# A change to a kernel

A Trainium2 kernel in raw Bass. Each change is traced through the code before it is run; then its result is given, and at the end why.

## The inputs

From the reference program:

~~~python
D_MODEL = 2048
BATCH = 1
SEQ = 256
DEPTH = 1
CHUNK = 64
Q_BLOCK = 128
D_PLE = 256
EPS = 1e-6
POOL_WIDTH = D_MODEL // 2
POOL_WINDOWS = (2, 4, 8, 16)
POOL_GROUPS = len(POOL_WINDOWS)
POOL_GROUP_WIDTH = POOL_WIDTH // POOL_GROUPS
V_HEAD = 128
MLA_HEADS = (D_MODEL // 2) // V_HEAD
MLA_WIDTH = MLA_HEADS * V_HEAD
QK_NOPE = 128
QK_ROPE = 64
QK_HEAD = QK_NOPE + QK_ROPE
Q_LORA = 512
KV_LORA = 512
ROPE_THETA = 10000.0
MIX_WIDTH = POOL_WIDTH + MLA_WIDTH
IN_COLS = POOL_WIDTH + Q_LORA + KV_LORA + QK_ROPE
PEER_HEADS = 8
PEER_NKEYS = 128
PEER_EXPERTS = PEER_NKEYS * PEER_NKEYS
PEER_DKEY = 256
PEER_HALF = PEER_DKEY // 2
PEER_TOPK = 16
PEER_TOK_BLOCK = 128
N_ATT_HEADS = 8
HEAD_DIM = 128
ATT_WIDTH = N_ATT_HEADS * HEAD_DIM
MOBA_BLOCK = 256
MOBA_TOPK = 3
Q_CHUNK = 128
N_SGU_GROUPS = 8
SGU_GROUP_DIM = 128
SGU_WIDTH = N_SGU_GROUPS * SGU_GROUP_DIM
SGU_CHUNK = 128
IN_WIDTH = 4 * ATT_WIDTH + 3 * SGU_WIDTH + 2 * D_MODEL
NEG_INF = -1e30
def setup_inputs(seed=0):
    out = dict(first_inputs(seed))
    for name, value in second_inputs(seed + 1).items():
        if name != "x":
            out[name + "_2"] = value
    return out
def setup_inputs(seed=0):
    import zlib
    import numpy as np
    out = dict(_drawn_inputs(seed))
    spreads = {}
    factors = {'mix_norm_gain': 3.028,
     'q_lat_gain': 8.0,
     'kv_lat_gain': 6.671,
     'q_norm_gain': 8.0,
     'k_norm_gain': 7.377,
     'ple_norm_gain': 193.078,
     'norm_g_2': 8.0,
     'q_norm_g_2': 34.932,
     'k_norm_g_2': 90.876,
     'sgu_norm_g_2': 24.292,
     'b_spatial_2': 9.861,
     'ffn_norm_gain': 4.114}
    for name, (base, spread) in spreads.items():
        noise = np.random.default_rng([zlib.crc32(name.encode()), seed]).standard_normal(out[name].shape)
        drawn = base * np.exp(spread * noise) if base else spread * noise
        out[name] = __import__('jax').numpy.asarray(drawn.astype(out[name].dtype))
    for name, factor in factors.items():
        out[name] = (out[name] * factor).astype(out[name].dtype)
    return out
~~~

## The kernel

This version passes the check below. Parts that the changes do not touch are left out, as marked.

~~~python
from contextlib import ExitStack
import numpy as np
import concourse.bass as bass
from concourse import mybir
F32, F32R = mybir.dt.float32, mybir.dt.float32r
I32, U32 = mybir.dt.int32, mybir.dt.uint32
ALU, ACT = mybir.AluOpType, mybir.ActivationFunctionType
AX = mybir.AxisListType.X
S = 256
NT = 2
D = 2048
DK = 16
EPS = 1e-6
POOL_W, POOL_WINDOWS = 1024, (2, 4, 8, 16)
NH, QN, QR, LORA = 8, 128, 64, 512
QH = QN + QR
CHUNK = 64
NKEYS = 128
AW = 1024
CW = 2048
NC = 512
RAW = 4
SPL = 2
GR = 8
UNITS = 16
LAG = 2
DIAGS = 8
TAIL = UNITS - LAG
ROW_ORDER = [(kind, unit, j) for p in range(UNITS) for j in range(16) for kind, unit in (("u", p + LAG), ("v", p)) if unit < UNITS]
ROW_AT = {what: n for n, what in enumerate(ROW_ORDER)}
EARLY = 2
SCHEDULE = (["d", "", "", "d", "", "", "", "d", "", "d", "", "s", "s"],
            ["dr", "r", "dr", "r", "r", "dr", "r", "dr", "r", "r", "sr", "r", "s"],
            ["dr", "r", "dr", "r", "r", "dr", "r", "dr", "r", "r", "sr", "r", "s"],
            ["p"] + ["r"] * 12)
NEG = -1e30
Z_W = D + QR
RSTD = 0
KEYS = 41
C_IN, C_ROPE, C_POOL, C_UQ, C_UKV, C_OUT, C_KEYS, C_PQ, C_PROJ, C_GATE, C_IN2, C_MERGE, C_OUT2, CHUNKS = (
    0, 16, 17, 18, 21, 25, 41, 42, 58, 60, 76, 132, 180, 196)
B_IN, B_ROPE, B_UQ, B_UKV, B_POOL, B_OUT, B_PQ, B_PROJ, B_GATE, B_IN2, B_MERGE, B_OUT2 = (
    0, 4, 5, 8, 12, 16, 20, 24, 28, 32, 46, 62)
E_MIX, E_FFN, E_PLE, E_NORM2, E_MERGED = range(5)
COLS, _at = {}, 0
for _n, _w in (("mix", 16), ("ffn", 16), ("ple", 16), ("norm2", 16), ("pool_scale", 8), ("q_lat", 4), ("kv_lat", 4),
               ("b_spatial", 8), ("q_nope", 1), ("k_nope", 1)):
    COLS[_n] = _at
    _at += _w
N_COLS = _at
ROWS, _at = {}, 0
for _n, _w in (("q_norm", QH), ("k_norm", QH), ("q_norm2", 128), ("k_norm2", 128), ("sgu", 128), ("inv_freq", 32),
               ("iota", 16)):
    ROWS[_n] = _at
    _at += _w
N_ROWS = _at
GAINS = {E_MIX: COLS["mix"], E_FFN: COLS["ffn"], E_PLE: COLS["ple"], E_NORM2: COLS["norm2"], E_MERGED: None}
SIGNALS = (
    "hi_done", "lo_done", "used", "evac0", "evac1", "consts",
    "turned", "turned_hi", "turned_lo", "squared", "mean_ok", "root_ok", "rstd_ok", "angle_ok", "sin_ok",
    "lat_T", "lat_hi", "lat_lo", "lat_sq", "lat_mean", "lat_root",
    "pool_mm", "pool_hi", "pool_lo", "ypool_mm", "ypool_hi", "ypool_lo",
    "head_sq", "head_mean", "head_root", "heads_ok", "head_T", "head_put_v", "head_put_a",
    "score_mm", "score_masked", "score_max", "score_exp", "prob_ok", "prob_T", "prob_put_v", "prob_put_a",
    "pv_mm", "pv_hi", "pv_lo",
    "proj_mm", "query_T", "query_hi", "query_lo", "query_mm", "query_out", "pT_hi", "pT_lo", "chosen", "early_used",
    "idx1_ok", "u_used", "v_used", "tail_used", "gate_in", "gate_exp", "act_ok", "w_ok", "diag_ok", "peer_in", "emb_ok",
    "grp_sq", "grp_mean", "grp_root", "grp_ok", "silu_a", "head2_T", "head2_put_v", "head2_put_a",
    "score2_mm", "score2_masked", "score2_max", "score2_exp", "prob2_ok", "prob2_T", "prob2_put_v", "prob2_put_a",
    "pv2_mm", "pv2_out", "att_T", "att_hi", "att_lo", "ws_ok",
    "gelu_ok", "sgu_sq", "sgu_ok", "silu_b", "sgu_mm", "sgu_out", "sgu_gated", "sgu_T", "sgu_hi", "sgu_lo",
    "merged_ok", "v_step",
    "load_x", "load_cols", "load_rows", "load_pos", "load_pool_op", "load_p", "load_ffn", "load_ws", "load_out",
)
def build(nc, x, cols, rows, positions, ffn_gain, pool_op, p_t, w_spatial_t, weights, expert_u, expert_v, out):
    with ExitStack() as ctx:
        def sb(name, shape, dt=F32):
            return ctx.enter_context(nc.sbuf_tensor(name, shape, dt))
        def placed():
            return -(-nc.sbuf_base // 32) * 32
        def over(name, base, at, shape, dt=F32R):
            return nc.alloc_sbuf_tensor_at(name, [128] + shape, dt, offset=base + 4 * at)
        sem = {n: ctx.enter_context(nc.semaphore(n)) for n in SIGNALS}
        landed = [ctx.enter_context(nc.semaphore(f"landed{r}")) for r in range(RAW)]
        row_in = [ctx.enter_context(nc.semaphore(f"row_in{r}")) for r in range(GR)]
        early_in = [ctx.enter_context(nc.semaphore(f"early_in{r}")) for r in range(2)]
        raw = sb("raw", [128, RAW, CW])
        whi = sb("whi", [128, SPL, CW], F32R)
        wlo = sb("wlo", [128, SPL, CW], F32R)
        xT_at = placed()
        xT = sb("xT", [128, 2, DK * S], F32R)
        h = sb("h", [128, NT, D])
        W_at = placed()
        W = sb("W", [128, 20736])
        colv = sb("colv", [128, N_COLS])
        rowv = sb("rowv", [128, N_ROWS])
        ident = sb("ident", [128, 128])
        mask = sb("mask", [128, 2, 256])
        tmp = sb("tmp", [128, 1024])
        pos = sb("pos", [128, NT], I32)
        trig = sb("trig", [128, 2, NT, 32])
# ... lines 102 to 105 left out
        ps = ctx.enter_context(nc.psum_tensor("ps", [128, 8, 512], F32))
        def w(at, *shape):
            n = int(np.prod(shape))
            v = W[:, at:at + n]
            if len(shape) == 2:
                v = v.rearrange("p (a b) -> p a b", a=shape[0])
            elif len(shape) == 3:
                v = v.rearrange("p (a b c) -> p a b c", a=shape[0], b=shape[1])
            return v
        def row(name, n):
            return rowv[:, ROWS[name]:ROWS[name] + n]
        def heads(ap, n):
            return ap.rearrange("p (h d) -> p h d", h=n)
        def per_head(ap, n, d):
            return ap.unsqueeze(2).broadcast_to([128, n, d])
        def per_dim(ap, n, d):
            return ap.unsqueeze(1).broadcast_to([128, n, d])
        def two(ap, g):
            return ap[:, 2 * g:2 * g + 2, :].rearrange("p k s -> p (k s)")
        xh = xT[:, 0, :].rearrange("p (k s) -> p k s", k=DK)
        xl = xT[:, 1, :].rearrange("p (k s) -> p k s", k=DK)
        POOL_OP = w(15488, 2, 4, 256)
# ... lines 128 to 137 left out
        KH, KL = over("KH", W_at, 16384, [CW]), over("KL", W_at, 18432, [CW])
# ... lines 139 to 154 left out
        B = w(0, NT, 7 * AW)
# ... lines 156 to 162 left out
        def part2(t, s, n=1):
            return B[:, t, s * AW:(s + n) * AW]
        o2 = [part2(0, 0), part2(1, 0)]
        def split_into(c):
            return (KH[:, :], KL[:, :]) if c == C_KEYS else (whi[:, c % SPL, :], wlo[:, c % SPL, :])
        def banks_of(b):
            return 2 * (b % 2)
        def evac_of(b):
            return sem[f"evac{b % 2}"], b // 2 + 1
        class Topk:
            def __init__(self, nh, at):
                self.nh = nh
                def piece(size, *shape):
                    nonlocal at
                    at += nh * size
                    v = tmp[:, at - nh * size:at]
                    if len(shape) == 2:
                        return v.rearrange("p (h a b) -> p h a b", a=shape[0], b=shape[1])
                    return v.rearrange("p (h a) -> p h a", h=nh)
                self.cand = piece(256, 16, 16)
                self.best, best_u, self.best_f = (piece(32, 2, 16) for _ in range(3))
# ... lines 184 to 191 left out
        def sync_program(sp):
            for t in range(NT):
                sp.dma_start(h[:, t, :], x[t * 128:(t + 1) * 128, :]).then_inc(sem["load_x"], 16)
            for c in range(CHUNKS):
                if c >= RAW:
                    sp.wait_ge(sem["used"], c - RAW + 1)
                sp.dma_start(raw[:, c % RAW, :], weights[c]).then_inc(landed[c % RAW], 16)
        def gpsimd_program(g):
            g.memset(tmp[:, 0:128], 1.0).then_inc(sem["consts"], 1)
            g.wait_ge(sem["consts"], 1)
            g.affine_select(out=ident[:, :], in_=tmp[:, 0:128], compare_op=ALU.is_equal, fill=0.0, base=0,
                            pattern=[[-1, 128]], channel_multiplier=1).then_inc(sem["consts"], 1)
            g.memset(mask[:, :, :], 0.0).then_inc(sem["consts"], 1)
            g.wait_ge(sem["consts"], 3)
            g.memset(mask[0:CHUNK, 0, 128 + CHUNK:256], NEG).then_inc(sem["consts"], 1)
            g.affine_select(out=mask[:, 1, 128:256], in_=mask[:, 1, 128:256], compare_op=ALU.is_ge, fill=NEG, base=0,
                            pattern=[[-1, 128]], channel_multiplier=1).then_inc(sem["consts"], 1)
            def gather(dst, table, t, c, signal):
                g.indirect_dma_start(dst, None, table[:, :],
                                     bass.IndirectOffsetOnAxis(idx[:, t, c:c + 1], 0)).then_inc(signal, 16)
            for r in range(EARLY * 16):
                g.wait_ge(sem["chosen"], 1)
                if r >= 2:
                    g.wait_ge(sem["early_used"], r - 1)
                gather(early[r % 2], expert_u, 0, r, early_in[r % 2])
            g.wait_ge(sem["early_used"], EARLY * 16)
            g.wait_ge(sem["pT_lo"], 1)
            g.wait_ge(sem["query_out"], 8)
            g.wait_ge(evac_of(B_PROJ + 3)[0], evac_of(B_PROJ + 3)[1])
            g.wait_ge(evac_of(B_PROJ + 2)[0], evac_of(B_PROJ + 2)[1])
            g.wait_ge(sem["chosen"], 4)
            for n, (kind, unit, j) in enumerate(ROW_ORDER):
                if n >= GR:
                    kind0, unit0, j0 = ROW_ORDER[n - GR]
                    if kind0 == "u":
                        g.wait_ge(sem["u_used"], 16 * (unit0 - LAG) + j0 + 1)
                    else:
                        g.wait_ge(sem["v_used"], 16 * unit0 + j0 + 1)
                        if unit0 >= TAIL:
                            g.wait_ge(sem["tail_used"], 16 * (unit0 - TAIL) + j0 + 1)
                if kind == "u" and unit >= NH and j == 0:
                    g.wait_ge(sem["idx1_ok"], unit - NH + 1)
                t, c = unit // NH, 16 * (unit % NH) + j
                gather(slots[n % GR], expert_u if kind == "u" else expert_v, t, c, row_in[n % GR])
            g.wait_ge(sem["load_ws"], 16)
            g.affine_select(out=heads(wsT, 8), in_=heads(wsT, 8), compare_op=ALU.is_ge, fill=0.0, base=0,
                            pattern=[[0, 8], [1, 128]], channel_multiplier=-1).then_inc(sem["ws_ok"], 1)
        def tensor_program(pe):
            def matmul3(o, a, b, start, stop):
                pe.matmul(o, a[0], b[0], start=start, stop=False)
                pe.matmul(o, a[0], b[1], start=False, stop=False)
                return pe.matmul(o, a[1], b[0], start=False, stop=stop)
            def block_step(b, c, qn, n_q, q0=0, cols_n=NC, lhs=None):
                lh, ll = lhs or (xh, xl)
                if qn == 0 and b >= 2:
                    pe.wait_ge(evac_of(b - 2)[0], evac_of(b - 2)[1])
                pe.wait_ge(sem["lo_done"], c + 1)
                hi, lo = whi[:, c % SPL, :], wlo[:, c % SPL, :]
                nk = 4 if cols_n == NC else DK
                for k in range(nk):
                    for t in range(NT):
                        s = slice(t * 128, (t + 1) * 128)
                        cs = slice(k * cols_n, (k + 1) * cols_n)
                        ks = q0 + qn * 4 + k
                        m = matmul3(ps[:, banks_of(b) + t, 0:cols_n], (lh[:, ks, s], ll[:, ks, s]), (hi[:, cs], lo[:, cs]),
                                    start=(qn == 0 and k == 0), stop=(qn == n_q - 1 and k == nk - 1))
                m.then_inc(sem["used"], 1)
            def block(b, c, n_q, **kw):
                for qn in range(n_q):
                    block_step(b, c + qn, qn, n_q, **kw)
            def turn(bank, src, g, signal):
                for k in range(2):
                    for t in range(NT):
                        m = pe.transpose(ps[:, bank, (2 * k + t) * 128:(2 * k + t + 1) * 128], src(t, 2 * g + k), ident[:, :])
                m.then_inc(signal, 1)
            def h_of(t, k):
                return h[:, t, k * 128:(k + 1) * 128]
            def entry(e, part, src=h_of):
                for g in (2 * part, 2 * part + 1):
                    if g >= 4:
                        pe.wait_ge(sem["turned_lo"], 8 * e + g - 3)
                    turn(4 + g % 4, src, g, sem["turned"])
            def entry_ready(e, part):
                pe.wait_ge(sem["turned_lo"], 8 * e + 2 * part + 2)
            pe.wait_ge(sem["consts"], 2)
            pe.wait_ge(sem["load_x"], 32)
            entry(E_MIX, 0)
            entry(E_MIX, 1)
            entry_ready(E_MIX, 0)
            block_step(B_IN, 0, 0, 4)
            entry(E_MIX, 2)
            entry_ready(E_MIX, 1)
            block_step(B_IN, 1, 1, 4)
            entry(E_MIX, 3)
            entry_ready(E_MIX, 2)
            block_step(B_IN, 2, 2, 4)
            entry_ready(E_MIX, 3)
            block_step(B_IN, 3, 3, 4)
            for n in range(1, 4):
                block(B_IN + n, C_IN + 4 * n, 4)
            block(B_ROPE, C_ROPE, 1, cols_n=QR)
            pe.wait_ge(sem["squared"], 2)
            pe.wait_ge(evac_of(B_IN + 3)[0], evac_of(B_IN + 3)[1])
            pe.wait_ge(evac_of(B_IN + 2)[0], evac_of(B_IN + 2)[1])
            for g in range(4):
                turn(4 + g, lambda t, k: z[:, t, POOL_W + k * 128:POOL_W + (k + 1) * 128], g, sem["lat_T"])
            pe.wait_ge(sem["load_pool_op"], 16)
            for k in range(8):
# ... lines 300 to 307 left out
            pe.wait_ge(sem["pool_lo"], 8)
            pe.wait_ge(sem["lo_done"], C_POOL + 1)
            phi, plo = whi[:, C_POOL % SPL, :], wlo[:, C_POOL % SPL, :]
            for k in range(8):
                b = 4 + k % 4
# ... lines 313 to 320 left out
            pe.wait_ge(sem["ypool_lo"], 8)
            pe.transpose(ps[:, 4, 0:128], ident[:, :], ident[:, :]).then_inc(sem["used"], 1)
            for n in range(3):
                block(B_UQ + n, C_UQ + n, 1, q0=8)
            for n in range(4):
                block(B_UKV + n, C_UKV + n, 1, q0=12)
            def pool_step(i):
                block_step(B_POOL + i // 2, C_OUT + i, i % 2, 2)
# ... lines 329 to 343 left out
            for t in range(NT):
                keys, qs = (t + 1) * 128, slice(t * 128, (t + 1) * 128)
                for g in range(4):
                    b, n = 6 + g % 2, 4 * t + g
                    if n >= 2:
                        pe.wait_ge(sem["score_masked"], n - 1)
                    for j in range(2):
                        k = 4 * (g // 2) + g % 2 + 2 * j
                        o = ps[:, b, j * keys:(j + 1) * keys]
                        pe.matmul(o, qT[:, k * S:(k + 1) * S][:, qs], kT[:, k * S:k * S + keys], start=True, stop=False)
                        r = slice(64 * (k % 2), 64 * (k % 2) + 64)
                        at = (k // 2) * S
                        m = pe.matmul(o, qrT[r, at:at + S][:, qs], krT[r, at:at + keys], start=False, stop=True)
                    m.then_inc(sem["score_mm"], 1)
                    if g % 2:
# ... lines 359 to 383 left out
            for n in range(4):
                block_step(B_OUT + n, C_OUT + 8 + 2 * n, 0, 2, q0=8)
                if n:
                    pe.wait_ge(evac_of(B_OUT + n - 1)[0], evac_of(B_OUT + n - 1)[1])
                    entry(E_FFN, n - 1)
                block_step(B_OUT + n, C_OUT + 9 + 2 * n, 1, 2, q0=8)
            pe.wait_ge(sem["lo_done"], C_KEYS + 1)
            pe.wait_ge(sem["turned_lo"], 8 * E_FFN + 5)
            pe.transpose(ps[:, 4, 0:128], ident[:, :], ident[:, :]).then_inc(sem["used"], 1)
            def query_step(i):
                if i == 0:
                    entry_ready(E_FFN, 0)
                if i < 3:
                    entry_ready(E_FFN, i)
                if i == 3:
                    entry_ready(E_FFN, 3)
                block_step(B_PQ + i // 4, C_PQ + i, i % 4, 4)
                if i == 1:
                    pe.wait_ge(evac_of(B_OUT + 3)[0], evac_of(B_OUT + 3)[1])
                    entry(E_FFN, 3)
            def query_turn(n):
                pe.wait_ge(evac_of(B_PQ + n)[0], evac_of(B_PQ + n)[1])
                if n == 0:
                    pe.wait_ge(sem["squared"], 4)
                else:
                    pe.wait_ge(sem["query_lo"], 2 * n)
                for g in range(2):
                    turn(4 + g, lambda t, k: qb[:, t, k * 128:(k + 1) * 128], g, sem["query_T"])
            def query_scores(n):
                pe.wait_ge(sem["query_lo"], 2 * n + 2)
                for t in range(NT):
                    if n:
                        pe.wait_ge(sem["query_out"], 2 * n - 1 + t)
                    for k in range(4):
                        s = slice(t * 128, (t + 1) * 128)
                        c = slice((4 * n + k) * 128, (4 * n + k + 1) * 128)
                        m = matmul3(ps[:, 6 + t, k * 128:(k + 1) * 128], (qh[:, k, s], ql[:, k, s]), (KH[:, c], KL[:, c]), start=True, stop=True)
                    m.then_inc(sem["query_mm"], 1)
# ... lines 422 to 431 left out
            for c in range(2):
                pe.wait_ge(sem["lo_done"], C_PROJ + c + 1)
                hi, lo = whi[:, (C_PROJ + c) % SPL, :], wlo[:, (C_PROJ + c) % SPL, :]
                for n in range(2):
                    b = B_PROJ + 2 * c + n
                    pe.wait_ge(evac_of(b - 2)[0], evac_of(b - 2)[1])
                    for t in range(NT):
                        for k in range(2):
                            cs = slice((n * 2 + k) * NC, (n * 2 + k + 1) * NC)
                            m = matmul3(ps[:, banks_of(b) + t, :], (pTh[:, k, t * 128:(t + 1) * 128], pTl[:, k, t * 128:(t + 1) * 128]),
                                        (hi[:, cs], lo[:, cs]), start=(k == 0), stop=(k == 1))
                    m.then_inc(sem["proj_mm"] if n == 0 else sem["used"], 1)
            pe.wait_ge(sem["query_out"], 8)
            pe.wait_ge(sem["query_lo"], 8)
# ... lines 446 to 475 left out
            def in2_step(i):
                if i < 4:
                    entry_ready(E_NORM2, i)
                block_step(B_IN2 + i // 4, C_IN2 + i, i % 4, 4)
                if i == 1:
                    pe.wait_ge(sem["emb_ok"], 4)
                    entry(E_NORM2, 3)
# ... lines 483 to 561 left out
                    b = 6 + g
                    if t:
                        pe.wait_ge(sem["sgu_out"], 4 * (g + 1))
                    else:
                        pe.wait_ge(sem["att_lo"], 3 + g)
                    for j in range(4):
                        k = 4 * g + j
                        m = pe.matmul(ps[:, b, j * 128:(j + 1) * 128], wsT[:, k * 128:(k + 1) * 128], part2(t, 5)[:, k * 128:(k + 1) * 128],
                                      start=True, stop=True)
                    m.then_inc(sem["sgu_mm"], 1)
                    merge_step(0, i)
                    i += 1
            pe.wait_ge(sem["sgu_gated"], 2)
            for g in range(4):
                turn(4 + g, lambda t, k: part2(t, 4)[:, k * 128:(k + 1) * 128], g, sem["sgu_T"])
            for i in range(8, 12):
                merge_step(0, i)
            for n in range(1, 4):
                for i in range(12):
                    merge_step(n, i)
                    if n == 3 and i == 10:
                        pe.wait_ge(sem["merged_ok"], 2)
                        pe.wait_ge(sem["sgu_lo"], 4)
                        entry(E_MERGED, 0, lambda t, k: merged[:, t, k * 128:(k + 1) * 128])
                    if n == 3 and i == 11:
                        pe.wait_ge(sem["merged_ok"], 6)
                        entry(E_MERGED, 1, lambda t, k: merged[:, t, k * 128:(k + 1) * 128])
                        entry(E_MERGED, 2, lambda t, k: merged[:, t, k * 128:(k + 1) * 128])
            for n in range(4):
                for qn in range(4):
                    if n == 0:
                        entry_ready(E_MERGED, qn)
                    block_step(B_OUT2 + n, C_OUT2 + 4 * n + qn, qn, 4)
                    if n == 0 and qn == 1:
                        pe.wait_ge(sem["merged_ok"], 8)
                        entry(E_MERGED, 3, lambda t, k: merged[:, t, k * 128:(k + 1) * 128])
        def scalar_program(a):
            def load(name, dst, src):
                a.dma_start(dst, src).then_inc(sem["load_" + name], 16)
            def split(c):
                a.wait_ge(landed[c % RAW], 16 * (c // RAW + 1))
                if c >= SPL and c != C_KEYS:
                    a.wait_ge(sem["used"], c - SPL + 1)
                a.activation(split_into(c)[0], raw[:, c % RAW, :], ACT.Copy).then_inc(sem["hi_done"], 1)
            def entry(e, part, used):
                a.wait_ge(sem["used"], used)
                for g in (2 * part, 2 * part + 1):
                    bank = ps[:, 4 + g % 4, :]
                    a.wait_ge(sem["turned"], 8 * e + g + 1)
                    if GAINS[e] is None:
                        a.activation(two(xh, g), bank, ACT.Copy).then_inc(sem["turned_hi"], 1)
                        continue
                    for k in range(2):
                        kk = GAINS[e] + 2 * g + k
                        m = a.activation(xh[:, 2 * g + k, :], bank[:, k * S:(k + 1) * S], ACT.Copy, scale=colv[:, kk:kk + 1])
                    m.then_inc(sem["turned_hi"], 1)
            def square_rows(e, t):
                if t == 0:
                    a.wait_ge(sem["turned_lo"], 8 * e + 8)
                if t:
                    a.wait_ge(sem["squared"], 2 * e + 1)
                a.activation(junk, h[:, t, :], ACT.Square, accum_out=st[:, RSTD + t:RSTD + t + 1]).then_inc(sem["squared"], 1)
            def root(n_mean, ap, mean, done):
                a.wait_ge(sem[mean], n_mean)
                a.activation(ap, ap, ACT.Sqrt).then_inc(sem[done], 1)
            load("cols", colv[:, :], cols)
            load("rows", rowv[:, :], rows.broadcast_to([128, N_ROWS]))
            load("pos", pos[:, :], positions)
            load("pool_op", W[:, 15488:15488 + 2048], pool_op)
            a.wait_ge(sem["load_cols"], 16)
            entry(E_MIX, 0, 0)
            split(0)
            entry(E_MIX, 1, 0)
            split(1)
            entry(E_MIX, 2, 0)
            split(2)
            entry(E_MIX, 3, 0)
            square_rows(E_MIX, 0)
            split(3)
            square_rows(E_MIX, 1)
            split(4)
            root(1, st[:, RSTD:RSTD + NT], "mean_ok", "root_ok")
            for c in range(5, 9):
                split(c)
            a.wait_ge(sem["angle_ok"], 1)
            a.activation(trig[:, :, :, :], trig[:, :, :, :], ACT.Sin).then_inc(sem["sin_ok"], 1)
            for c in range(9, 18):
                split(c)
            a.wait_ge(sem["used"], C_ROPE + 1)
            for g in range(4):
                a.wait_ge(sem["lat_T"], g + 1)
# ... lines 653 to 676 left out
            def squares(rows_, n, ss):
                for k in range(NH):
                    m = a.activation(junk[:, k * n:(k + 1) * n], rows_[:, k, 0:n], ACT.Square, accum_out=ss[:, k:k + 1])
                return m
            a.wait_ge(sem["ypool_lo"], 8)
            for t in range(NT):
# ... lines 683 to 700 left out
            puts = ([(qT, g, COLS["q_nope"]) for g in (1, 3)] + [(kT, g, COLS["k_nope"]) for g in (1, 3)] + [(qrT, 1, None), (krT, 1, None)])
            a.wait_ge(sem["used"], C_OUT)
            for (dst, g, gain), n in zip(puts, (2, 4, 6, 8, 10, 12)):
                a.wait_ge(sem["head_T"], n)
                s = 1.0 if gain is None else colv[:, gain:gain + 1]
                a.activation(dst[:, g * 512:(g + 1) * 512], ps[:, 4 + g % 4, :], ACT.Copy, scale=s).then_inc(sem["head_put_a"], 1)
            def exps(t, p, scale, mx, sums, n, max_ok, done):
                a.wait_ge(sem[max_ok], n)
                for k in range(NH):
                    m = a.activation(p[:, k, :], p[:, k, :], ACT.Exp, bias=mx[:, k:k + 1], scale=scale, accum_out=sums[:, k:k + 1])
                m.then_inc(sem[done], 1)
# ... lines 712 to 715 left out
            for k in range(0, NH, 2):
                a.wait_ge(sem["prob_T"], k + 1)
                a.activation(pT[:, k, :], ps[:, 4 + k % 4, 0:384], ACT.Copy).then_inc(sem["prob_put_a"], 1)
            a.wait_ge(sem["used"], C_UKV + 4)
            for g in range(NH // 2):
                a.wait_ge(sem["pv_mm"], g + 1)
# ... lines 722 to 730 left out
            def query_step(i):
                split(43 + i)
                if i == 1:
                    entry(E_FFN, 3, C_KEYS + 1)
                    square_rows(E_FFN, 0)
                if i == 2:
# ... lines 737 to 740 left out
                if i % 4 == 3:
                    b = B_PQ + i // 4
                    a.wait_ge(sem["used"], C_PQ + i + 1)
                    if i > 3:
                        a.wait_ge(sem["query_T"], 2 * (i // 4))
                    for t in range(NT):
                        m = a.activation(qb[:, t, :], ps[:, banks_of(b) + t, :], ACT.Copy, scale=st[:, RSTD + t:RSTD + t + 1])
                    m.then_inc(evac_of(b)[0], 1)
            def query_turn(n):
                for g in range(2):
                    a.wait_ge(sem["query_T"], 2 * n + g + 1)
                    if n:
                        a.wait_ge(sem["query_mm"], 2 * n)
                    a.activation(two(qh, g), ps[:, 4 + g, :], ACT.Copy).then_inc(sem["query_hi"], 1)
            def query_scores(n):
                for t in range(NT):
                    a.wait_ge(sem["query_mm"], 2 * n + t + 1)
                    if t == 0 and n >= 2:
                        a.wait_ge(sem["chosen"], n - 1)
                    dst = s1[:, n * NC:(n + 1) * NC] if t else s0[n % 2]
                    a.activation(dst, ps[:, 6 + t, :], ACT.Copy).then_inc(sem["query_out"], 1)
# ... lines 762 to 773 left out
            for c in range(2):
                for n in range(2):
                    b = B_PROJ + 2 * c + n
                    a.wait_ge(*((sem["proj_mm"], c + 1) if n == 0 else (sem["used"], C_PROJ + c + 1)))
                    if b == B_PROJ:
                        a.wait_ge(sem["query_mm"], 8)
                    for t in range(NT):
                        m = a.activation(proj[:, t, (2 * c + n) * NC:(2 * c + n + 1) * NC], ps[:, banks_of(b) + t, :], ACT.Copy)
                    m.then_inc(evac_of(b)[0], 1)
            def gate_exps(t):
                a.wait_ge(sem["gate_in"], t + 1)
                a.activation(gate[:, t, :], gate[:, t, :], ACT.Exp).then_inc(sem["gate_exp"], 1)
            def gelu_unit(unit):
                t, c = unit // NH, 16 * (unit % NH)
                if unit < LAG:
                    a.wait_ge(sem["early_used"], 16 * (unit + 1))
                else:
                    a.wait_ge(sem["u_used"], 16 * (unit - LAG + 1))
                a.activation(act[:, t, c:c + 16], act[:, t, c:c + 16], ACT.Gelu_apprx_tanh).then_inc(sem["act_ok"], 1)
# ... lines 793 to 811 left out
            def sigmoids(b, last, sg_free, n):
                a.wait_ge(sem["used"], last + 1)
                if n:
                    a.wait_ge(sg_free, n)
                for t in range(NT):
                    m = a.activation(sg[:, t, :], ps[:, banks_of(b) + t, :], ACT.Sigmoid, scale=st[:, RSTD + t:RSTD + t + 1])
                m.then_inc(evac_of(b)[0], 1)
            for n in range(4):
# ... lines 820 to 835 left out
            def in2_step(i):
                split(C_IN2 + i + 1)
                if i == 1:
                    entry(E_NORM2, 3, C_IN2)
                    square_rows(E_NORM2, 0)
                if i == 2:
                    square_rows(E_NORM2, 1)
                if i == 3:
                    root(4, st[:, RSTD:RSTD + NT], "mean_ok", "root_ok")
            def group_squares(ap, signal):
                a.activation(junk[:, 0:AW], ap, ACT.Square).then_inc(sem[signal], 1)
# ... lines 847 to 885 left out
            def merge_step(n, i):
                c, b = C_MERGE + 12 * n + i, B_MERGE + 4 * n
                split(c + 1)
                if i == 3:
                    a.wait_ge(sem["rstd_ok"], 4)
                    sigmoids(b, c, sem["merged_ok"], 2 * n)
                if i == 9:
                    sigmoids(b + 2, c, *evac_of(b + 1))
# ... lines 894 to 903 left out
                root(5 + t, st[:, 32:40], "grp_mean", "grp_root")
                merge_step(0, 2 + t)
            for t in range(NT):
                a.activation(part2(t, 6), part2(t, 6), ACT.Silu).then_inc(sem["silu_b"], 1)
            for i in range(4, 8):
                merge_step(0, i)
            a.wait_ge(sem["pv2_mm"], 4)
            for g in range(4):
                a.wait_ge(sem["sgu_T"], g + 1)
                a.activation(two(sTh, g), ps[:, 4 + g, :], ACT.Copy).then_inc(sem["sgu_hi"], 1)
            for i in range(8, 12):
                merge_step(0, i)
            for n in range(1, 4):
                for i in range(12):
                    merge_step(n, i)
                    if n == 3 and i == 10:
                        entry(E_MERGED, 0, C_MERGE + 48 - 2)
                    if n == 3 and i == 11:
                        entry(E_MERGED, 1, C_MERGE + 48 - 2)
                        entry(E_MERGED, 2, C_MERGE + 48 - 2)
            for n in range(4):
                for qn in range(4):
                    c = C_OUT2 + 4 * n + qn
                    if c + 1 < CHUNKS:
                        split(c + 1)
                    if n == 0 and qn == 1:
                        entry(E_MERGED, 3, C_OUT2)
                a.wait_ge(*evac_of(B_OUT2 + n))
                for t in range(NT):
                    a.dma_start(out[t * 128:(t + 1) * 128, n * NC:(n + 1) * NC], h[:, t, n * NC:(n + 1) * NC]).then_inc(sem["load_out"], 16)
            a.wait_ge(sem["load_out"], 16 * 4 * NT)
        def vector_program(v):
            steps = [0]
            def own(ins):
                ins.then_inc(sem["v_step"], 1)
                steps[0] += 1
                return steps[0]
            def settled(n=None):
                v.wait_ge(sem["v_step"], n or steps[0])
            def split(c):
                hi, lo = split_into(c)
                v.wait_ge(sem["hi_done"], c + 1)
                v.tensor_tensor(lo, raw[:, c % RAW, :], hi.bitcast(F32), ALU.subtract).then_inc(sem["lo_done"], 1)
            def entry(e, part):
                for g in (2 * part, 2 * part + 1):
                    bank = ps[:, 4 + g % 4, :]
                    v.wait_ge(sem["turned_hi"], 8 * e + g + 1)
                    if GAINS[e] is None:
                        v.tensor_tensor(two(xl, g), bank, two(xh, g).bitcast(F32), ALU.subtract).then_inc(sem["turned_lo"], 1)
                        continue
                    for k in range(2):
                        kk = GAINS[e] + 2 * g + k
                        m = v.scalar_tensor_tensor(xl[:, 2 * g + k, :], bank[:, k * S:(k + 1) * S], colv[:, kk:kk + 1],
                                                   xh[:, 2 * g + k, :].bitcast(F32), ALU.mult, ALU.subtract)
                    m.then_inc(sem["turned_lo"], 1)
            def row_rstd(e):
                ss = st[:, RSTD:RSTD + NT]
                v.wait_ge(sem["squared"], 2 * e + 2)
                v.tensor_scalar(ss, ss, 1.0 / D, EPS, ALU.mult, ALU.add).then_inc(sem["mean_ok"], 1)
                v.wait_ge(sem["root_ok"], e + 1)
                v.reciprocal(ss, ss).then_inc(sem["rstd_ok"], 1)
                v.wait_ge(sem["rstd_ok"], e + 1)
            def scaled_out(b, c, dst, scale, cols_n=NC):
                v.wait_ge(sem["used"], c + 1)
                for t in range(NT):
                    m = v.tensor_scalar(dst(t), ps[:, banks_of(b) + t, 0:cols_n], st[:, scale + t:scale + t + 1], None, ALU.mult)
                m.then_inc(evac_of(b)[0], 1)
            def residual_in(b, c, at):
                v.wait_ge(sem["used"], c + 1)
                for t in range(NT):
                    m = v.tensor_tensor(h[:, t, at], ps[:, banks_of(b) + t, :], h[:, t, at], ALU.add)
                m.then_inc(evac_of(b)[0], 1)
            def angles():
                TWO_PI = 2 * np.pi
                C1 = 6.28125
                C2 = float(np.float32(np.round((TWO_PI - C1) * 2 ** 19) / 2 ** 19))
                C3 = float(TWO_PI - C1 - C2)
                ang, turns = tmp[:, 256:320].rearrange("p (t f) -> p t f", t=NT), tmp[:, 320:384].rearrange("p (t f) -> p t f", t=NT)
                v.wait_ge(sem["load_pos"], 16)
                own(v.tensor_copy(st[:, 8:8 + NT], pos[:, :]))
                settled()
                v.wait_ge(sem["load_rows"], 16)
                for t in range(NT):
                    own(v.tensor_scalar(ang[:, t, :], row("inv_freq", 32), st[:, 8 + t:9 + t], None, ALU.mult))
                settled()
# ... lines 989 to 1021 left out
            split(17)
            scaled_out(B_ROPE, C_ROPE, lambda t: z[:, t, D:Z_W], RSTD, cols_n=QR)
            for g in range(4):
                v.wait_ge(sem["lat_hi"], g + 1)
# ... lines 1026 to 1070 left out
            def head_rstd(ss, n, n_mean, sums, mean, rooted):
                v.wait_ge(sem[sums], n_mean)
                v.tensor_scalar(ss, ss, 1.0 / n, EPS, ALU.mult, ALU.add).then_inc(sem[mean], 1)
                v.wait_ge(sem[rooted], n_mean)
                own(v.reciprocal(ss, ss))
                settled()
            v.wait_ge(sem["sin_ok"], 1)
            for t in range(NT):
# ... lines 1079 to 1103 left out
                split(27 + 2 * t)
                residual_in(B_POOL + t, C_OUT + 1 + 2 * t, slice(t * NC, (t + 1) * NC))
            puts = ([(qT, g, COLS["q_nope"]) for g in (0, 2)] + [(kT, g, COLS["k_nope"]) for g in (0, 2)] + [(qrT, 0, None), (krT, 0, None)])
            for (dst, g, gain), n in zip(puts, (1, 3, 5, 7, 9, 11)):
# ... lines 1108 to 1113 left out
            def masked_scores(t, p, which, scale, between, mm, masked, done, maxed):
# ... lines 1115 to 1127 left out
                v.tensor_scalar(mx, mx, -scale, None, ALU.mult).then_inc(sem[maxed], 1)
            v.wait_ge(sem["consts"], 5)
            for t in range(NT):
                def pool_steps(i):
                    split(30 + 2 * t + i)
                    if i:
                        residual_in(B_POOL + 2 + t, C_OUT + 5 + 2 * t, slice((2 + t) * NC, (3 + t) * NC))
                masked_scores(t, prob[t], 0, QH ** -0.5, pool_steps, "score_mm", "score_masked", None, "score_max")
            for t in range(NT):
# ... lines 1137 to 1148 left out
            for n in range(4):
# ... lines 1150 to 1152 left out
                split(35 + 2 * n)
                residual_in(B_OUT + n, C_OUT + 9 + 2 * n, slice(n * NC, (n + 1) * NC))
            split(42)
            def query_step(i):
                split(43 + i)
                if i == 1:
                    entry(E_FFN, 3)
                if i == 3:
                    row_rstd(E_FFN)
            def query_turn(n):
                for g in range(2):
                    v.wait_ge(sem["query_hi"], 2 * n + g + 1)
                    v.tensor_tensor(two(ql, g), ps[:, 4 + g, :], two(qh, g).bitcast(F32), ALU.subtract).then_inc(sem["query_lo"], 1)
# ... lines 1166 to 1174 left out
            def top16(sets, between):
                last = [steps[0]] * len(sets)
                todo = [lambda s_, o, i: v.max(o[:, 0:8], s_),
                        lambda s_, o, i: v.max_index(i[:, 0:8], o[:, 0:8], s_),
                        lambda s_, o, i: v.match_replace(s_, o[:, 0:8], s_, -3.0e38),
                        lambda s_, o, i: v.max(o[:, 8:16], s_),
                        lambda s_, o, i: v.max_index(i[:, 8:16], o[:, 8:16], s_)]
                for do in todo:
                    between()
                    for n, (s_, o, i) in enumerate(sets):
                        settled(last[n])
                        last[n] = own(do(s_, o, i))
            def best_keys(tk, scores, best, best_f, between):
                top16([(scores[:, k, j, :], best[:, k, j, :], tk.best_u[:, k, j, :]) for k in range(tk.nh) for j in range(2)], between)
                settled()
                own(v.tensor_copy(best_f, tk.best_u))
# ... lines 1191 to 1220 left out
            def early_dots():
                for r in range(EARLY * 16):
                    slot = early[r % 2]
                    v.wait_ge(early_in[r % 2], 16 * (r // 2 + 1))
                    v.tensor_tensor_reduce(slot, slot, xn[:, 0, :], 1.0, 0.0, ALU.mult, ALU.add, act[:, 0, r:r + 1]).then_inc(sem["early_used"], 1)
                    yield
            def at_step(n):
# ... lines 1228 to 1230 left out
                def go():
                    for what in next(todo):
                        if what == "d":
                            query_step(next(query))
                        elif what == "s":
                            if turns:
                                query_turn(turns.pop())
                        elif what == "p":
                            split(C_PROJ + 1)
                        else:
                            next(early_row, None)
                return go
            early_row = early_dots()
            for n in range(4):
# ... lines 1245 to 1251 left out
            def nothing():
                pass
            best1v = best1.rearrange("p (n a b) -> p n a b", n=NH, a=2)
            best1_fv = best1_f.rearrange("p (n a b) -> p n a b", n=NH, a=2)
            def keys_later(n):
                best_keys(one_head, s1[:, n * 256:(n + 1) * 256].rearrange("p (h a b) -> p h a b", h=1, a=2),
                          best1v[:, n:n + 1], best1_fv[:, n:n + 1], nothing)
            def experts_later(n):
                best_experts(one_head, best1v[:, n:n + 1], best1_fv[:, n:n + 1], idx[:, 1, n * 16:(n + 1) * 16].unsqueeze(1),
                             gate[:, 1, n * 16:(n + 1) * 16], nothing, sem["idx1_ok"])
            def gates_in(t):
                g3 = heads(gate[:, t, :], NH)
                settled()
                own(v.tensor_copy(st[:, 72:80].unsqueeze(2), g3[:, :, 0:1]))
                settled()
                v.tensor_tensor(g3, g3, per_head(st[:, 72:80], NH, 16), ALU.subtract).then_inc(sem["gate_in"], 1)
            def gates_out(t):
                g3 = heads(gate[:, t, :], NH)
                v.wait_ge(sem["gate_exp"], t + 1)
                own(v.tensor_reduce(st[:, 56:64], g3, AX, ALU.add))
                settled()
                own(v.reciprocal(st[:, 56:64], st[:, 56:64]))
                settled()
                own(v.tensor_tensor(g3, g3, per_head(st[:, 56:64], NH, 16), ALU.mult))
                settled()
            def unit_weights(unit):
                t, cs = unit // NH, slice(16 * (unit % NH), 16 * (unit % NH) + 16)
                v.wait_ge(sem["act_ok"], unit + 1)
                v.tensor_tensor(act[:, t, cs], act[:, t, cs], gate[:, t, cs], ALU.mult).then_inc(sem["w_ok"], 1)
            def peer_in(t, bank, b):
                cs = slice(b * NC, (b + 1) * NC)
                v.tensor_tensor(h[:, t, cs], ps[:, bank + b, :], h[:, t, cs], ALU.add).then_inc(sem["peer_in"], 1)
            split(60)
            split(61)
# ... lines 1286 to 1334 left out
            for n in range(4):
                for qn in range(4):
# ... lines 1337 to 1342 left out
                    if n == 3 and qn:
                        entry(E_NORM2, qn - 1)
                cs = slice(n * NC, (n + 1) * NC)
                v.wait_ge(*evac_of(B_GATE + n))
                for t in range(NT):
                    own(v.tensor_tensor(sg[:, t, :], sg[:, t, :], proj[:, t, cs], ALU.mult))
                settled()
                for t in range(NT):
                    m = v.tensor_tensor(h[:, t, cs], h[:, t, cs], sg[:, t, :], ALU.add)
                m.then_inc(sem["emb_ok"], 1)
            def in2_step(i):
                split(C_IN2 + i + 1)
                if i == 1:
                    entry(E_NORM2, 3)
                if i == 3:
                    row_rstd(E_NORM2)
                if i % 4 == 3:
                    n = i // 4
                    scaled_out(B_IN2 + n, C_IN2 + i, lambda t: B[:, t, n * NC:(n + 1) * NC], RSTD)
            def group_norm(ap, gain, ss, n, sums, n_sums, done):
                v.wait_ge(sem[sums], n_sums)
                own(v.tensor_reduce(ss, heads(junk[:, 0:AW], 8), AX, ALU.add))
                settled()
                v.tensor_scalar(ss, ss, 1.0 / 128, EPS, ALU.mult, ALU.add).then_inc(sem["grp_mean"], 1)
                v.wait_ge(sem["grp_root"], n)
                own(v.reciprocal(ss, ss))
                settled()
                own(v.tensor_tensor(heads(ap, 8), heads(ap, 8), per_head(ss, 8, 128), ALU.mult))
                settled()
                v.tensor_tensor(heads(ap, 8), heads(ap, 8), per_dim(row(gain, 128), 8, 128), ALU.mult).then_inc(sem[done], 1)
# ... lines 1373 to 1403 left out
            for t in range(NT):
                for g in range(2):
                    v.wait_ge(sem["pv2_mm"], 2 * t + g + 1)
                    for j in range(4):
                        k = 4 * g + j
                        s = slice(k * 128, (k + 1) * 128)
                        v.scalar_tensor_tensor(o2[t][:, s], ps[:, 6 + g, j * 128:(j + 1) * 128], st[:, 48 + 8 * t + k:49 + 8 * t + k],
                                               part2(t, 3)[:, s], ALU.mult, ALU.mult).then_inc(sem["pv2_out"], 1)
# ... lines 1412 to 1417 left out
            def merge_step(n, i):
                c, b = C_MERGE + 12 * n + i, B_MERGE + 4 * n
                cs = slice(n * NC, (n + 1) * NC)
                split(c + 1)
                if i == 5:
                    v.wait_ge(sem["used"], c + 1)
                    v.wait_ge(*evac_of(b))
                    for t in range(NT):
                        m = v.tensor_tensor(merged[:, t, cs], ps[:, banks_of(b + 1) + t, :], sg[:, t, :], ALU.mult)
                    m.then_inc(evac_of(b + 1)[0], 1)
                if i == 11:
                    v.wait_ge(sem["used"], c + 1)
                    v.wait_ge(*evac_of(b + 2))
                    v.wait_ge(*evac_of(b + 1))
                    own(v.tensor_tensor(sg[:, 0, :], ps[:, banks_of(b + 3), :], sg[:, 0, :], ALU.mult))
                    v.tensor_tensor(sg[:, 1, :], ps[:, banks_of(b + 3) + 1, :], sg[:, 1, :], ALU.mult).then_inc(evac_of(b + 3)[0], 1)
                    settled()
                    v.wait_ge(*evac_of(b + 3))
                    for t in range(NT):
                        v.tensor_tensor(merged[:, t, cs], merged[:, t, cs], sg[:, t, :], ALU.add).then_inc(sem["merged_ok"], 1)
            merge_step(0, 0)
            merge_step(0, 1)
# ... lines 1440 to 1443 left out
            for t in range(NT):
                for g in range(2):
                    v.wait_ge(sem["sgu_mm"], 2 * t + g + 1)
                    for j in range(4):
                        k = 4 * g + j
                        s = slice(k * 128, (k + 1) * 128)
                        bs = colv[:, COLS["b_spatial"] + k:COLS["b_spatial"] + k + 1]
                        v.scalar_tensor_tensor(part2(t, 4)[:, s], ps[:, 6 + g, j * 128:(j + 1) * 128], bs, part2(t, 4)[:, s],
# ... lines 1452 to 1470 left out
            for n in range(4):
                for qn in range(4):
                    c = C_OUT2 + 4 * n + qn
                    if c + 1 < CHUNKS:
                        split(c + 1)
                    if n == 0 and qn == 1:
                        entry(E_MERGED, 3)
                residual_in(B_OUT2 + n, C_OUT2 + 4 * n + 3, slice(n * NC, (n + 1) * NC))
        sync_program(nc.sync)
        gpsimd_program(nc.gpsimd)
# ... lines 1481 to 1483 left out
def blocks_of(wt):
    K, N = wt.shape
    return wt.reshape(K // 512, 4, 128, N // NC, NC).transpose(3, 0, 2, 1, 4).reshape(-1, 128, CW)
def kernel(**inputs):
    import concourse.bacc as bacc
# ... lines 1489 to 1505 left out
    def col(v):
        return v.reshape(-1, 128).T
    cols = np.concatenate([col(a["mix_norm_gain"]), col(a["ffn_norm_gain"]), col(a["ple_norm_gain"]), col(a["norm_g_2"]), col(a["pool_scale"]),
                           col(a["q_lat_gain"]), col(a["kv_lat_gain"]), a["b_spatial_2"].T,
# ... lines 1510 to 1527 left out
    aps = {k: nc.dram_tensor("in_" + k, v.shape, mybir.dt.from_np(v.dtype), kind="ExternalInput").ap() for k, v in arrays.items()}
    out = nc.dram_tensor("out", (S, D), F32, kind="ExternalOutput").ap()
# ... lines 1530 to 1533 left out
~~~

## The check

Each version is built for the chip and then run in the instruction-level simulator with its race detector on. The run must end, and the outputs must be finite and agree with the reference within bounds. A version can fail by a data race, a semaphore race, a deadlock, NaN or inf, wrong values, a read of memory that it has not written, or a refusal by the build. The simulator fills memory that was never written with NaN and refuses most reads of bytes that still belong to an earlier tile.

## Change 1, to the kernel above

~~~diff
--- before.py
+++ after.py
@@ -41,6 +41,9 @@
     0, 16, 17, 18, 21, 25, 41, 42, 58, 60, 76, 132, 180, 196)
 B_IN, B_ROPE, B_UQ, B_UKV, B_POOL, B_OUT, B_PQ, B_PROJ, B_GATE, B_IN2, B_MERGE, B_OUT2 = (
     0, 4, 5, 8, 12, 16, 20, 24, 28, 32, 46, 62)
+OTHER_CHUNKS = (C_POOL, C_KEYS, C_PROJ, C_PROJ + 1)
+SPLIT_BEFORE = [c - 2 * SPL if c - SPL == C_KEYS else c - SPL for c in range(CHUNKS)]
+HI_USED = [sum(b not in OTHER_CHUNKS for b in range(c + 1)) for c in range(CHUNKS)]
 E_MIX, E_FFN, E_PLE, E_NORM2, E_MERGED = range(5)
 COLS, _at = {}, 0
 for _n, _w in (("mix", 16), ("ffn", 16), ("ple", 16), ("norm2", 16), ("pool_scale", 8), ("q_lat", 4), ("kv_lat", 4),
@@ -56,7 +59,7 @@
 N_ROWS = _at
 GAINS = {E_MIX: COLS["mix"], E_FFN: COLS["ffn"], E_PLE: COLS["ple"], E_NORM2: COLS["norm2"], E_MERGED: None}
 SIGNALS = (
-    "hi_done", "lo_done", "used", "evac0", "evac1", "consts",
+    "hi_done", "lo_done", "hi_used", "used", "evac0", "evac1", "consts",
     "turned", "turned_hi", "turned_lo", "squared", "mean_ok", "root_ok", "rstd_ok", "angle_ok", "sin_ok",
     "lat_T", "lat_hi", "lat_lo", "lat_sq", "lat_mean", "lat_root",
     "pool_mm", "pool_hi", "pool_lo", "ypool_mm", "ypool_hi", "ypool_lo",
@@ -245,16 +248,22 @@
                 lh, ll = lhs or (xh, xl)
                 if qn == 0 and b >= 2:
                     pe.wait_ge(evac_of(b - 2)[0], evac_of(b - 2)[1])
-                pe.wait_ge(sem["lo_done"], c + 1)
                 hi, lo = whi[:, c % SPL, :], wlo[:, c % SPL, :]
                 nk = 4 if cols_n == NC else DK
+                def product(k, t, x, w_, start, stop):
+                    s = slice(t * 128, (t + 1) * 128)
+                    cs = slice(k * cols_n, (k + 1) * cols_n)
+                    return pe.matmul(ps[:, banks_of(b) + t, 0:cols_n], x[:, q0 + qn * 4 + k, s], w_[:, cs], start=start, stop=stop)
+                pe.wait_ge(sem["hi_done"], c + 1)
                 for k in range(nk):
                     for t in range(NT):
-                        s = slice(t * 128, (t + 1) * 128)
-                        cs = slice(k * cols_n, (k + 1) * cols_n)
-                        ks = q0 + qn * 4 + k
-                        m = matmul3(ps[:, banks_of(b) + t, 0:cols_n], (lh[:, ks, s], ll[:, ks, s]), (hi[:, cs], lo[:, cs]),
-                                    start=(qn == 0 and k == 0), stop=(qn == n_q - 1 and k == nk - 1))
+                        product(k, t, lh, hi, qn == 0 and k == 0, False)
+                        m = product(k, t, ll, hi, False, False)
+                m.then_inc(sem["hi_used"], 1)
+                pe.wait_ge(sem["lo_done"], c + 1)
+                for k in range(nk):
+                    for t in range(NT):
+                        m = product(k, t, lh, lo, False, qn == n_q - 1 and k == nk - 1)
                 m.then_inc(sem["used"], 1)
             def block(b, c, n_q, **kw):
                 for qn in range(n_q):
@@ -601,7 +610,11 @@
             def split(c):
                 a.wait_ge(landed[c % RAW], 16 * (c // RAW + 1))
                 if c >= SPL and c != C_KEYS:
-                    a.wait_ge(sem["used"], c - SPL + 1)
+                    if SPLIT_BEFORE[c] in OTHER_CHUNKS:
+                        a.wait_ge(sem["used"], SPLIT_BEFORE[c] + 1)
+                    else:
+                        a.wait_ge(sem["hi_used"], HI_USED[SPLIT_BEFORE[c]])
+                        a.wait_ge(sem["lo_done"], SPLIT_BEFORE[c] + 1)
                 a.activation(split_into(c)[0], raw[:, c % RAW, :], ACT.Copy).then_inc(sem["hi_done"], 1)
             def entry(e, part, used):
                 a.wait_ge(sem["used"], used)
@@ -943,6 +956,8 @@
             def split(c):
                 hi, lo = split_into(c)
                 v.wait_ge(sem["hi_done"], c + 1)
+                if c >= SPL and c != C_KEYS:
+                    v.wait_ge(sem["used"], SPLIT_BEFORE[c] + 1)
                 v.tensor_tensor(lo, raw[:, c % RAW, :], hi.bitcast(F32), ALU.subtract).then_inc(sem["lo_done"], 1)
             def entry(e, part):
                 for g in (2 * part, 2 * part + 1):
~~~

### Trace

**Step 1. The diff, hunk by hunk.**
- Constants: `OTHER_CHUNKS` = (17, 41, 58, 59); `SPLIT_BEFORE[c]` is the previous owner of slot `c % SPL`; `HI_USED[c]` counts chunks up to c outside `OTHER_CHUNKS`.
- `SIGNALS`: one more semaphore, `hi_used`.
- `block_step`: the triple product becomes a pass over `whi` ending in `hi_used`, then a pass over `wlo` ending in `used`. Banks `banks_of(b)+t`.
- Scalar `split`: the `used` wait becomes `hi_used` plus `lo_done`, except after other chunks.
- Vector `split`: an explicit `used` wait before `wlo` is written.

**Step 2. The tables.** With SPL = 2, `SPLIT_BEFORE[2]` = 0, `[18]` = 16, `[19]` = 17, `[42]` = 40, `[60]` = 58. For c = 43, c−2 = 41 is `C_KEYS`, which `split_into` sends to KH/KL, so slot 1 was last owned by 39, and c−4 = 39. Entries 0 and 1 are negative but both readers test `c >= SPL`. `HI_USED[0]` = 1, `[16]` = 17, `[18]` = 18, `[39]` = 39, `[42]` = 41, `[56]` = 55, `[60]` = 57. All names used are module globals defined above the insertion.

**Step 3. Does `hi_used` count match the PE's steps?** Chunks 0..15 (IN) and 16 (ROPE) run `block_step`: 17 increments. Chunk 17 is raised by the identity transpose, with no `block_step`. UQ 18..20 and UKV 21..24 follow, then OUT 25..40: `pool_step(i)` uses 25+i and the later loop 33..40. Chunk 41 is again a transpose; PQ 42..57 uses `query_step`; 58 and 59 end in their own `used` increments. After chunk 39, 40−1 = 39 steps; after 42, 43−2 = 41. IN2 and OUT2 visibly use `block_step`. The gate steps and the body of tensor `merge_step` are left out; the old `used` arithmetic shows one completion per chunk in order, but that each passes through `block_step` is not printed.

**Step 4. Is `whi` overwritten too soon?** First trip: scalar `split(2)` writes `whi[:,0]`. Its readers for chunk 0 are both hi products, finished at `hi_used` ≥ 1, and the Vector subtract, finished at `lo_done` ≥ 1. Both are waited for. Middle: `split(43)` waits `hi_used` ≥ 39 and `lo_done` ≥ 40, covering chunk 39's readers. `split(19)` follows the pool chunk, which reads both hi and lo outside `block_step`; it takes `used` ≥ 18. `split(60)` and `split(61)` likewise wait 59 and 60. Last: `split(195)` waits for chunk 193. The TensorE page of the Trainium skill states that matmuls start and complete in program order, so the increment on the last hi matmul covers the earlier ones.

**Step 5. Is `wlo` overwritten too soon?** This buffer is still being read after `hi_used`, so the old transitive guard through `hi_done` is gone. Vector `split(2)` now has `v.wait_ge(sem["used"], SPLIT_BEFORE[c] + 1)`, i.e. 1, raised by the last lo matmul of chunk 0. For c = 43 the value is 40, chunk 39's lo pass. For c = 60 it is 59. That line restores the lost order.

**Step 6. Does the PE read each half only after it is written?** `hi_done` ≥ c+1 precedes the hi pass, and scalar splits run in chunk order. `lo_done` ≥ c+1 precedes the lo pass. The pool, keys and projection code waits `lo_done`, which follows `hi_done` through the Vector wait. `raw` slot reuse waits `used` ≥ c−3; chunk c−4's `used` follows its lo pass, hence both its splits.

**Step 7. PSUM flags.** For qn = 0, k = 0, each t issues `lh·hi` first with start True, then `ll·hi` with False. t = 0 and t = 1 use different banks, so the second start cannot clear the first's bits; the PSUM page says only the bank holding the output is cleared. The lo pass has start False, and stop True only at the last k of the last qn, one per t. ROPE has `nk` = 16: the index `q0 + qn*4 + k` runs 0..15 and `cs` covers 0..1023 in 64s. Products per element are the same three; only fp32 accumulation order differs. Operand types are unchanged, and `m` carries one increment in each pass.

**Step 8. Can the new waits close a cycle?** Scalar: the former `used` ≥ c−1 implied both new waits, so nothing there is stricter; c = 43 fell from 42 to chunk 39. Vector: it formerly waited `hi_done` c+1, which came after `used` ≥ c−1, so the new explicit wait was already implied. The PE waits earlier on `hi_done` and unchanged on `lo_done`. Every new wait is implied by an old one, so no new cycle arises.

**Step 9. Did other code lean on the removed scalar wait?** What is lost is knowledge of chunk c−2's lo pass: reads of `lh` and `wlo`, writes to its block's banks. Scalar reads of those banks carry their own waits, such as `a.wait_ge(sem["used"], C_PQ + i + 1)` or the `sigmoids` line. Scalar writes of `xh` in `entry` take an explicit `used` and also wait `turned`, issued after earlier PE work. Example: `entry(E_MERGED, 0, C_MERGE + 48 - 2)` waits chunks through i = 9. The latent, head and PV phases have `used` ≥ C_ROPE+1, C_OUT and C_UKV+4.

KEYS has no wait: `split(41)` writes KH over W. Before, `split(40)` gave `used` ≥ 39; now it gives chunk 38's hi pass. The missing lo pass reads `xh` and `wlo`, not W, so earlier attention products remain covered.

At c = 43 the dropped fact is the bank-4 transpose of chunk 41. The next printed scalar `entry(E_FFN, 3, C_KEYS + 1)` waits it explicitly; Vector then follows `turned_hi`. Parts of `query_step`, `merge_step` and the gate loop are left out.

**Step 10. Semaphore races and space.** `hi_used` has one incrementer, the PE in order, and no clears; a wait value is met by one definite increment. `SIGNALS` holds 110 names and 14 more are in lists, 124 in all of the 256 on the core, of which some are reserved. No memory grows.

**Step 11. Weighing.** No fault was found. The riskiest new access is the Vector write to `wlo` while chunk c−2's lo pass may run, closed by `v.wait_ge(sem["used"], SPLIT_BEFORE[c] + 1)`; next is chunk 43's slot, closed by the −2·SPL entry. The remaining doubt lies in the unprinted gate and merge steps. The forecast is a pass.

Verdict before the run: it passes the check (chance of passing: 90 in 100).

### Result

The version passed the check. It also gave the right result on a Trainium2 chip.

## Why change 1 passed

A near version failed with a data race:

~~~text
RaceCondition: Single-core race (core 0)
WRITE(whi) without proper synchronization with prior op READ(whi) which is DVE instruction #26, but this WRITE is only synchronized with DVE instructions through #22.
Prior Instruction I-11755 : DVE TensorTensor wait:S[used]>=4 out=[dt.float32r@wlo_set+2048:[[4096, 128], [1, 2048]]] in=[dt.float32@raw_set+2048:[[8192, 128], [1, 2048]], dt.float32@whi_set+2048:[[4096, 128], [1, 2048]]] op=AluOpType.subtract  update:S[lo_done]++1
[cut]
~~~

From that version to this one:

~~~diff
--- before.py
+++ after.py
@@ -615,4 +615,5 @@
                     else:
                         a.wait_ge(sem["hi_used"], HI_USED[SPLIT_BEFORE[c]])
+                        a.wait_ge(sem["lo_done"], SPLIT_BEFORE[c] + 1)
                 a.activation(split_into(c)[0], raw[:, c % RAW, :], ACT.Copy).then_inc(sem["hi_done"], 1)
             def entry(e, part, used):
~~~

The easiest break is the reuse of a `whi` slot. It has two readers: the PE's hi pass, and the Vector subtract `v.tensor_tensor(lo, raw[:, c % RAW, :], hi.bitcast(F32), ALU.subtract)`. The kernel before the change guarded both with one wait, because `used` came only after the PE had waited for `lo_done`. Now `hi_used` comes before the PE's `lo_done` wait, so it says nothing about the subtract. `a.wait_ge(sem["lo_done"], SPLIT_BEFORE[c] + 1)` restores that order.

The near version lacks only this line. The message's prior reader waits `S[used]>=4`, reads `raw` and `whi` at offset 2048 and writes `wlo` at 2048. That fits Vector `split(5)`: `SPLIT_BEFORE[5]` = 3, slot 1, raw slot 1. The WRITE instruction is cut. It is likely Scalar `split(7)`, which without the line waits only for its raw chunk to land and for `hi_used` ≥ `HI_USED[5]` = 6.

The `wlo` half is kept by Vector's explicit `used` wait. The rule, from code and message: an overwrite must be ordered after every reader.

The trace in hindsight. The forecast was right, for the right cause. Step 4 decided it: it names both readers of chunk 0's `whi` and the wait that covers each. The near version's message confirms the Vector reader.

Step 9 is false in "the dropped fact is the bank-4 transpose of chunk 41". The old wait at c = 43 was `used` ≥ 42. `split(42)` now gives `hi_used` ≥ 40, so chunk 40's hi pass is known, and chunk 40's lo pass is dropped as well as chunk 41's transpose. `entry(E_FFN, 3, C_KEYS + 1)` waits `used` ≥ 42 and covers both.

Step 3 (gate and merge steps) and step 9 rested partly on left-out lines. The pass settles the `hi_used` counts there; the chip's right result is from the run given.

To carry over. When a slot's release signal is moved earlier, list every reader of that slot on every engine. Check that the overwriter waits for each one that the old, later signal covered only transitively.
